# Layer 1 attention for the later latent queries moved into a new phase that runs beside the expert gathers

A Trainium2 kernel in raw Bass, reviewed for correctness before it was run.

## The reference

~~~python
import math
import jax, jax.numpy as jnp
from jax import lax
import numpy as np
D_MODEL = 1024
BATCH = 1
SEQ = 512
DEPTH = 2
GRID_W = 64
CTX_LEN = 256
EPS = 1e-6
N_HEADS = 8
N_KV_HEADS = 2
GQA_GROUP = N_HEADS // N_KV_HEADS
HEAD_DIM = 64
AXIS_DIM = HEAD_DIM // 2
ATT_W = N_HEADS * HEAD_DIM
KV_W = N_KV_HEADS * HEAD_DIM
ATT_SCALE = HEAD_DIM ** -0.5
ROPE_THETA = 10000.0
Q_BLOCK = 128
SC_W = 512
CONV_K = 3
HY_W = 512
HY_ORDER = 2
HY_BANDS = 16
HY_EMB = 1 + 2 * HY_BANDS
HY_FH = 64
HY_FAST_DECAY = 0.3
HY_SLOW_DECAY = 1.5
HY_DECAY_TARGET = 1e-2
PEER_HEADS = 8
PEER_NKEYS = 128
PEER_N = PEER_NKEYS * PEER_NKEYS
PEER_DK = 128
PEER_TOPK = 16
PEER_CHUNK = 128
Q0 = 0
K0 = Q0 + ATT_W
V0 = K0 + KV_W
SC0 = V0 + KV_W
HY0 = SC0 + 3 * SC_W
GT0 = HY0 + (HY_ORDER + 1) * HY_W
IN_W = GT0 + 3 * D_MODEL
kernel_name = 'hybrid_attn_conv_hyena_peer_dit'
def _rmsnorm(x, g):
    xf = x.astype(jnp.float32)
    y = xf * lax.rsqrt(jnp.mean(xf * xf, axis=-1, keepdims=True) + EPS)
    return (y * g.astype(jnp.float32)).astype(x.dtype)
def _dwconv3(u, w):
    up = jnp.pad(u, ((0, 0), (1, 1), (0, 0)))
    return up[:, :-2] * w[0] + up[:, 1:-1] * w[1] + up[:, 2:] * w[2]
def _axial_rope(x):
    L = x.shape[1]
    pos = jnp.arange(L, dtype=jnp.int32)
    row = (pos // GRID_W).astype(jnp.float32)
    col = (pos % GRID_W).astype(jnp.float32)
    inv = jnp.power(ROPE_THETA, -jnp.arange(0, AXIS_DIM, 2, dtype=jnp.float32) / AXIS_DIM)
    def rot(xa, p):
        ang = p[:, None] * inv[None, :]
        cos = jnp.cos(ang)[None, :, None, :]
        sin = jnp.sin(ang)[None, :, None, :]
        x1, x2 = jnp.split(xa.astype(jnp.float32), 2, axis=-1)
        return jnp.concatenate([x1 * cos - x2 * sin, x2 * cos + x1 * sin], axis=-1)
    xr, xc = jnp.split(x, 2, axis=-1)
    return jnp.concatenate([rot(xr, row), rot(xc, col)], axis=-1).astype(x.dtype)
def _attend(q, k, v):
    s = jnp.einsum('bqhgd,bkhd->bhgqk', q, k, preferred_element_type=jnp.float32) * ATT_SCALE
    p = jax.nn.softmax(s, axis=-1).astype(v.dtype)
    return jnp.einsum('bhgqk,bkhd->bqhgd', p, v)
def _latent_attention(q, k_all, v_all):
    B, S = q.shape[:2]
    nb = S // Q_BLOCK
    qb = q.reshape(B, nb, Q_BLOCK, N_KV_HEADS, GQA_GROUP, HEAD_DIM).transpose(1, 0, 2, 3, 4, 5)
    ob = lax.map(lambda qi: _attend(qi, k_all, v_all), qb)
    return ob.transpose(1, 0, 2, 3, 4, 5).reshape(B, S, ATT_W)
def _short_conv(p, w):
    bg, cg, xs = jnp.split(p, 3, axis=-1)
    return bg * _dwconv3(cg * xs, w)
def _hyena_filter_fft(L, w1, b1, f1, w2, b2, f2, w3, decay):
    t = jnp.linspace(0.0, 1.0, L, dtype=jnp.float32)[:, None]
    w = 2.0 * math.pi * jnp.arange(L, dtype=jnp.float32)[:, None] / L
    bands = jnp.linspace(1e-4, HY_BANDS - 1, HY_BANDS, dtype=jnp.float32)[None, :]
    z = jnp.concatenate([t, jnp.cos(bands * w), -jnp.sin(bands * w)], axis=-1)
    h = jnp.sin(f1.astype(jnp.float32) * (z @ w1.astype(jnp.float32) + b1.astype(jnp.float32)))
    h = jnp.sin(f2.astype(jnp.float32) * (h @ w2.astype(jnp.float32) + b2.astype(jnp.float32)))
    h = (h @ w3.astype(jnp.float32)).reshape(L, HY_ORDER, 2, HY_W)
    window = jnp.exp(-t[:, :, None] * jnp.abs(decay.astype(jnp.float32)))
    h = h * window[:, :, None, :]
    h = h / jnp.sum(jnp.abs(h), axis=(0, 2), keepdims=True)
    hf, hb = h[:, :, 0], h[:, :, 1]
    k = jnp.concatenate([hf, jnp.zeros_like(hf[:1]), hb[:0:-1]], axis=0)
    return jnp.fft.rfft(k, axis=0)
def _long_conv(u, kf, bias):
    L = u.shape[1]
    uf = u.astype(jnp.float32)
    y = jnp.fft.irfft(jnp.fft.rfft(uf, n=2 * L, axis=1) * kf[None], n=2 * L, axis=1)[:, :L]
    return (y + uf * bias.astype(jnp.float32)).astype(u.dtype)
def _hyena(p, conv_w, conv_b, kf, bias):
    u = _dwconv3(p, conv_w) + conv_b
    v, x1, x2 = jnp.split(u, HY_ORDER + 1, axis=-1)
    z = v
    for o, gate in enumerate((x1, x2)):
        z = gate * _long_conv(z, kf[:, o], bias[o])
    return z
def _merge(gate_pre, y_att, y_sc, y_hy, w_att, w_sc, w_hy, w_o):
    g_att, g_sc, g_hy = jnp.split(jax.nn.sigmoid(gate_pre), 3, axis=-1)
    m = g_att * (y_att @ w_att) + g_sc * (y_sc @ w_sc) + g_hy * (y_hy @ w_hy)
    return m @ w_o
def _peer(tok, wq, subkeys, u_tab, v_tab):
    T, D = tok.shape
    def chunk(hc):
        q = (hc @ wq).reshape(PEER_CHUNK, PEER_HEADS, 2, PEER_DK // 2)
        s = jnp.einsum('chpd,hpnd->chpn', q, subkeys, preferred_element_type=jnp.float32)
        s1, i1 = lax.top_k(s[:, :, 0], PEER_TOPK)
        s2, i2 = lax.top_k(s[:, :, 1], PEER_TOPK)
        cand = (s1[..., :, None] + s2[..., None, :]).reshape(PEER_CHUNK, PEER_HEADS, PEER_TOPK * PEER_TOPK)
        sc, ic = lax.top_k(cand, PEER_TOPK)
        e = (jnp.take_along_axis(i1, ic // PEER_TOPK, axis=-1) * PEER_NKEYS
             + jnp.take_along_axis(i2, ic % PEER_TOPK, axis=-1))
        g = jax.nn.softmax(sc, axis=-1)
        a = jax.nn.gelu(jnp.einsum('chkd,cd->chk', u_tab[e], hc, preferred_element_type=jnp.float32),
                        approximate=False)
        return jnp.einsum('chk,chkd->cd', (g * a).astype(v_tab.dtype), v_tab[e])
    out = lax.map(chunk, tok.reshape(T // PEER_CHUNK, PEER_CHUNK, D))
    return out.reshape(T, D)
def setup_inputs(seed: int = 0) -> dict:
    key = jax.random.key(seed)
    ks = list(jax.random.split(key, 40))
    cnt = [0]
    def nrm(shape, scale):
        k = ks[cnt[0]]
        cnt[0] += 1
        return jax.random.normal(k, shape, jnp.float32) * scale
    L = DEPTH
    D = D_MODEL
    dec = jnp.linspace(math.log(HY_DECAY_TARGET) / HY_SLOW_DECAY, math.log(HY_DECAY_TARGET) / HY_FAST_DECAY,
                       HY_W, dtype=jnp.float32)
    return {
        'x': nrm((BATCH, SEQ, D), 1.0),
        'c': nrm((BATCH, D), 1.0),
        'ctx': nrm((BATCH, CTX_LEN, D), 1.0),
        'c_ctx': nrm((D,), 1.0),
        'w_mod': nrm((L, D, 6 * D), D ** -0.5),
        'b_mod': nrm((L, 6 * D), 0.02),
        'g_norm1': 1.0 + nrm((L, D), 0.02),
        'g_norm2': 1.0 + nrm((L, D), 0.02),
        'w_in': nrm((L, D, IN_W), D ** -0.5),
        'q_gain': 1.0 + nrm((L, HEAD_DIM), 0.02),
        'k_gain': 1.0 + nrm((L, HEAD_DIM), 0.02),
        'sc_conv_w': nrm((L, CONV_K, SC_W), CONV_K ** -0.5),
        'hy_conv_w': nrm((L, CONV_K, (HY_ORDER + 1) * HY_W), CONV_K ** -0.5),
        'hy_conv_b': nrm((L, (HY_ORDER + 1) * HY_W), 0.02),
        'hy_w1': nrm((L, HY_EMB, HY_FH), HY_EMB ** -0.5),
        'hy_b1': nrm((L, HY_FH), 0.02),
        'hy_f1': 1.0 + nrm((L, HY_FH), 0.02),
        'hy_w2': nrm((L, HY_FH, HY_FH), HY_FH ** -0.5),
        'hy_b2': nrm((L, HY_FH), 0.02),
        'hy_f2': 1.0 + nrm((L, HY_FH), 0.02),
        'hy_w3': nrm((L, HY_FH, HY_ORDER * 2 * HY_W), HY_FH ** -0.5),
        'hy_decay': dec[None, None, :] + nrm((L, HY_ORDER, HY_W), 0.1),
        'hy_bias': nrm((L, HY_ORDER, HY_W), 1.0),
        'w_br_att': nrm((L, ATT_W, D), ATT_W ** -0.5),
        'w_br_sc': nrm((L, SC_W, D), SC_W ** -0.5),
        'w_br_hy': nrm((L, HY_W, D), HY_W ** -0.5),
        'w_out': nrm((L, D, D), D ** -0.5),
        'peer_wq': nrm((L, D, PEER_HEADS * PEER_DK), D ** -0.5),
        'peer_subkeys': nrm((L, PEER_HEADS, 2, PEER_NKEYS, PEER_DK // 2), (PEER_DK // 2) ** -0.5),
        'peer_u': nrm((L, PEER_N, D), D ** -0.5),
        'peer_v': nrm((L, PEER_N, D), PEER_HEADS ** -0.5),
        'g_final': 1.0 + nrm((D,), 0.02),
    }
def reference(x, c, ctx, c_ctx, w_mod, b_mod, g_norm1, g_norm2, w_in, q_gain, k_gain, sc_conv_w,
              hy_conv_w, hy_conv_b, hy_w1, hy_b1, hy_f1, hy_w2, hy_b2, hy_f2, hy_w3, hy_decay, hy_bias,
              w_br_att, w_br_sc, w_br_hy, w_out, peer_wq, peer_subkeys, peer_u, peer_v, g_final):
    B, S, D = x.shape
    Lc = ctx.shape[1]
    cond_lat = jax.nn.silu(c)
    cond_ctx = jax.nn.silu(c_ctx)
    for l in range(DEPTH):
        need_ctx = l < DEPTH - 1
        mod_lat = (cond_lat @ w_mod[l] + b_mod[l])[:, None, :]
        mod_ctx = cond_ctx @ w_mod[l] + b_mod[l]
        sh1, sc1, gt1, sh2, sc2, gt2 = jnp.split(mod_lat, 6, axis=-1)
        csh1, csc1, cgt1, csh2, csc2, cgt2 = jnp.split(mod_ctx, 6, axis=-1)
        hy_params = (hy_w1[l], hy_b1[l], hy_f1[l], hy_w2[l], hy_b2[l], hy_f2[l], hy_w3[l], hy_decay[l])
        h = _rmsnorm(x, g_norm1[l]) * (1.0 + sc1) + sh1
        hc = _rmsnorm(ctx, g_norm1[l]) * (1.0 + csc1) + csh1
        p = h @ w_in[l]
        q = _axial_rope(_rmsnorm(p[..., Q0:K0].reshape(B, S, N_HEADS, HEAD_DIM), q_gain[l]))
        k = _axial_rope(_rmsnorm(p[..., K0:V0].reshape(B, S, N_KV_HEADS, HEAD_DIM), k_gain[l]))
        v = p[..., V0:SC0].reshape(B, S, N_KV_HEADS, HEAD_DIM)
        if need_ctx:
            pc = hc @ w_in[l]
            kvc = pc[..., K0:SC0]
        else:
            kvc = hc @ w_in[l][:, K0:SC0]
        kc = _rmsnorm(kvc[..., :KV_W].reshape(B, Lc, N_KV_HEADS, HEAD_DIM), k_gain[l])
        vc = kvc[..., KV_W:].reshape(B, Lc, N_KV_HEADS, HEAD_DIM)
        k_all = jnp.concatenate([kc, k], axis=1)
        v_all = jnp.concatenate([vc, v], axis=1)
        y_att = _latent_attention(q, k_all, v_all)
        y_sc = _short_conv(p[..., SC0:HY0], sc_conv_w[l])
        y_hy = _hyena(p[..., HY0:GT0], hy_conv_w[l], hy_conv_b[l], _hyena_filter_fft(S, *hy_params), hy_bias[l])
        x = x + gt1 * _merge(p[..., GT0:], y_att, y_sc, y_hy, w_br_att[l], w_br_sc[l], w_br_hy[l], w_out[l])
        if need_ctx:
            qc = _rmsnorm(pc[..., Q0:K0].reshape(B, Lc, N_HEADS, HEAD_DIM), q_gain[l])
            yc_att = _attend(qc.reshape(B, Lc, N_KV_HEADS, GQA_GROUP, HEAD_DIM), kc, vc).reshape(B, Lc, ATT_W)
            yc_sc = _short_conv(pc[..., SC0:HY0], sc_conv_w[l])
            yc_hy = _hyena(pc[..., HY0:GT0], hy_conv_w[l], hy_conv_b[l], _hyena_filter_fft(Lc, *hy_params),
                           hy_bias[l])
            ctx = ctx + cgt1 * _merge(pc[..., GT0:], yc_att, yc_sc, yc_hy, w_br_att[l], w_br_sc[l], w_br_hy[l],
                                      w_out[l])
        h2 = _rmsnorm(x, g_norm2[l]) * (1.0 + sc2) + sh2
        if need_ctx:
            h2c = _rmsnorm(ctx, g_norm2[l]) * (1.0 + csc2) + csh2
            tok = jnp.concatenate([h2.reshape(B * S, D), h2c.reshape(B * Lc, D)], axis=0)
            f = _peer(tok, peer_wq[l], peer_subkeys[l], peer_u[l], peer_v[l])
            x = x + gt2 * f[:B * S].reshape(B, S, D)
            ctx = ctx + cgt2 * f[B * S:].reshape(B, Lc, D)
        else:
            f = _peer(h2.reshape(B * S, D), peer_wq[l], peer_subkeys[l], peer_u[l], peer_v[l])
            x = x + gt2 * f.reshape(B, S, D)
    return _rmsnorm(x, g_final)
_drawn_inputs = setup_inputs
def setup_inputs(seed=0):
    import zlib
    import numpy as np
    out = dict(_drawn_inputs(seed))
    spreads = {}
    factors = {'g_norm2': 2.696,
     'q_gain': 8.0,
     'k_gain': 8.0,
     'hy_b1': 3.53,
     'hy_f1': 7.195,
     'hy_b2': 3.219,
     'hy_f2': 8.0,
     'g_final': 2.873}
    for name, (base, spread) in spreads.items():
        noise = np.random.default_rng([zlib.crc32(name.encode()), seed]).standard_normal(out[name].shape)
        drawn = base * np.exp(spread * noise) if base else spread * noise
        out[name] = __import__('jax').numpy.asarray(drawn.astype(out[name].dtype))
    for name, factor in factors.items():
        out[name] = (out[name] * factor).astype(out[name].dtype)
    return out
~~~

## The kernel before

This version passed the check below.

Parts that the change does not touch are left out, as marked.

~~~python
import itertools
import math
from contextlib import ExitStack
import numpy as np
import concourse.bass as bass
from concourse import mybir
F32 = mybir.dt.float32
F32R = mybir.dt.float32r
U32 = mybir.dt.uint32
I32 = mybir.dt.int32
ALU = mybir.AluOpType
ACT = mybir.ActivationFunctionType
AX = mybir.AxisListType
P = 128
D = 1024
DEPTH = 2
L_LAT, L_CTX = 512, 256
T_ALL = L_LAT + L_CTX
KD = D // P
NT_LAT, NT_CTX = L_LAT // P, L_CTX // P
NT = NT_LAT + NT_CTX
GROUP_TILES = 2
GROUP_W = GROUP_TILES * P
GRID_W = 64
HEADS, KV_HEADS, HD = 8, 2, 64
TOP, BOTTOM = slice(0, 64), slice(64, P)
PAIRS = HEADS // 2
W_BR = 512
KB_BR = W_BR // P
EPS = 1e-6
FH = 64
BANDS = 16
EMB = 1 + 2 * BANDS
B_Q, B_K, B_V = 0, 4, 5
B_SC, B_HY, B_GATE = 6, 18, 30
N_IN = 54
SH1, SC1, GT1, SH2, SC2, GT2 = (KD * i for i in range(6))
N_MOD = 6 * KD
PH, NK, DK, TOPK = 8, 128, 64, 16
N_EXP = NK * NK
C_BMOD, C_G1, C_G2 = 0, N_MOD, N_MOD + KD
C_SCW = C_G2 + KD
C_HYW = C_SCW + 3 * KB_BR
C_HYB = C_HYW + 3 * 3 * KB_BR
C_FIL = C_HYB + 3 * KB_BR
N_COLS = C_FIL + 4
TWO_PI = 2.0 * math.pi
PI_HI = 6.28125
PI_MID = float(np.float32(np.frombuffer(np.array([np.float32(TWO_PI - PI_HI)]).view(np.uint32) & np.uint32(0xFFFFF000), np.float32)[0]))
PI_LO = TWO_PI - PI_HI - PI_MID
ROUND = 1.5 * 2.0 ** 23
# ... lines 52 to 95 left out
class Phase:
# ... lines 97 to 101 left out
    def sem(self, name):
        s = self.nc.alloc_semaphore(f"{name}_{self.tag}")
# ... lines 104 to 114 left out
class Chip:
    def __init__(self, nc, ctx, io):
        self.nc, self.io = nc, io
        self.arena_at, self.views = (nc.sbuf_base + 31) // 32 * 32, {}
        self.arena = ctx.enter_context(nc.sbuf_tensor("arena", [P, 204 * 256], F32))
        sb = lambda n, s: ctx.enter_context(nc.sbuf_tensor(n, s, F32))
# ... lines 121 to 124 left out
        self.cond4 = ctx.enter_context(nc.sbuf_tensor("cond4", [P, KD, 4], F32R))
# ... lines 126 to 130 left out
        self.psum = ctx.enter_context(nc.psum_tensor("psum", [P, 8 * 512], F32))
        self.mod_rows = [nc.dram_tensor(f"mod_rows{layer}", (2, N_MOD, P), F32).ap() for layer in range(DEPTH)]
# ... lines 133 to 311 left out
class Experts:
    SUM_LAG, FETCH = 2, 3
# ... lines 314 to 341 left out
    def sem(self, name):
        s = self.c.nc.alloc_semaphore(f"expert_{name}_{Phase.count}")
# ... lines 344 to 348 left out
    EARLY = 4
# ... lines 350 to 558 left out
class FilterMlp:
# ... lines 560 to 591 left out
    PIECES = 9
# ... lines 593 to 619 left out
def phase_mod(c, layer, lay):
    nc, io = c.nc, c.io
    HALF = KD // 2
    RAW = 7
    chunks = 6 * D // 512
    raw = c.own(24, RAW, HALF * 512)
    DEEP = 3
# ... lines 627 to 631 left out
    SQUARES = 16
    with Phase(nc) as ph:
# ... lines 634 to 661 left out
        def _(act):
# ... lines 663 to 667 left out
            for n in range(2 * chunks):
# ... lines 669 to 674 left out
                if SQUARES <= n < SQUARES + NT:
# ... lines 676 to 680 left out
                    nc.scalar.activation(junk[:, t % 2], c.xs[:, t], ACT.Square,
                                         accum_out=c.stat[:, 0, t:t + 1]).then_inc(sq, 1)
                if n == SQUARES + NT + 1:
                    act.wait_ge(ms, 1)
# ... lines 685 to 697 left out
        def _(pe):
# ... lines 699 to 724 left out
            for s in range(2):
                nc.tensor.transpose(c.psum[0:N_MOD, s * P:(s + 1) * P], c.mod[:, :, s], c.ident[:]).then_inc(mod_turned, 1)
        @ph.block.vector
        def _(dve):
# ... lines 729 to 731 left out
            split(nc, nc.vector, c.cond4[:, :, 0:2], c.cond4[:, :, 2:4], c.cond[:]).then_inc(cond_split, 1)
            nc.vector.tensor_copy(sel[0:4], c.ident[0:4, 0:2]).then_inc(cond_split, 1)
            dve.wait_ge(cond_split, 3)
            nc.vector.tensor_tensor(sel[0:4], sel[0:4], c.ident[0:4, 2:4], ALU.add).then_inc(cond_split, 1)
            for n in range(2 * chunks):
                dve.wait_ge(hi_ready, n + 1)
# ... lines 738 to 760 left out
def phase_mod_beside(c, layer, lay, share, moves):
    nc, io = c.nc, c.io
    HALF = KD // 2
    SLOTS = 6
# ... lines 765 to 767 left out
    TURNED = 3 * 512
    with Phase(nc, gathers=True) as ph:
# ... lines 770 to 819 left out
        def _(pe):
# ... lines 821 to 844 left out
            for s in range(2):
                nc.tensor.transpose(c.psum[0:N_MOD, s * P:(s + 1) * P], c.mod[:, :, s], c.ident[:]).then_inc(mod_turned, 1)
        @ph.block.vector
        def _(dve):
# ... lines 849 to 866 left out
def act_norm(c, act, tiles, sq, ms, root):
    nc, junk = c.nc, c.at(185, 2, D)
    for i, t in enumerate(tiles):
        if i >= 2:
            act.wait_ge(sq, i - 1)
        nc.scalar.activation(junk[:, i % 2], c.xs[:, t], ACT.Square, accum_out=c.stat[:, 0, i:i + 1]).then_inc(sq, 1)
    act.wait_ge(ms, 1)
    nc.scalar.activation(c.stat[:, 1, 0:len(tiles)], c.stat[:, 1, 0:len(tiles)], ACT.Sqrt).then_inc(root, 1)
# ... lines 875 to 930 left out
def phase_norm1_apart(c, tiles, s, into, xn, junk, ring_of, by_vector, share, moves=()):
# ... lines 932 to 934 left out
    with Phase(nc, gathers=share.experts is not None) as ph:
# ... lines 936 to 941 left out
        def _(sp):
            ring.load(sp, None)
            for dst, src in moves:
                sp.dma_start(dst, src).then_inc(moved, 16)
            if moves:
                sp.wait_ge(moved, 16 * len(moves))
# ... lines 948 to 955 left out
        def _(act):
            for i, t in enumerate(tiles):
                if i >= 2:
                    act.wait_ge(sq, i - 1)
                nc.scalar.activation(junk[i % 2], c.xs[:, t], ACT.Square, accum_out=c.stat[:, 0, i:i + 1]).then_inc(sq, 1)
            share.scalar(act, 0)
            act.wait_ge(ms, 1)
# ... lines 963 to 989 left out
        def _(pe):
            share.tensor(pe, 0)
            pe.wait_ge(steps, 1 + n_tiles)
            for k in range(KD):
# ... lines 994 to 999 left out
                share.tensor(pe, k + 1)
def phase_qkv(c, layer, full, lay, moves=()):
    nc, io = c.nc, c.io
    qT, kT, vN = lay.qT, lay.kT, lay.vK
# ... lines 1004 to 1007 left out
    with Phase(nc) as ph:
# ... lines 1009 to 1015 left out
        def _(sp):
            sp.dma_start(gain, io["gains"][layer:layer + 1].to_broadcast([P, 640])).then_inc(gain_in, 16)
            for dst, src in moves:
                sp.dma_start(dst, src).then_inc(moved, 16)
            if moves:
                sp.wait_ge(moved, 16 * len(moves))
# ... lines 1022 to 1056 left out
        def _(act):
# ... lines 1058 to 1064 left out
            for t in tiles:
# ... lines 1066 to 1072 left out
                act.wait_ge(ms, t + 1)
                nc.scalar.activation(ssq[:, t % 2, lo // HD:10], ssq[:, t % 2, lo // HD:10], ACT.Sqrt).then_inc(root, 1)
                if t >= 2:
                    keep(t - 2)
# ... lines 1077 to 1079 left out
        def _(dve):
            st = Steps(dve, steps)
            def means(t):
# ... lines 1083 to 1091 left out
                st.wait()
                nc.vector.tensor_scalar(ssq[:, p, h0:10], ssq[:, p, h0:10], 1.0 / HD, EPS, ALU.mult, ALU.add).then_inc(ms, 1)
            means(0)
            dve.wait_ge(gain_in, 16)
            for t in tiles:
# ... lines 1097 to 1106 left out
                    st.do(nc.vector.tensor_scalar(rr[:, p, 0:HEADS], rr[:, p, 0:HEADS], HD ** -0.5, None, ALU.mult))
                    st.wait()
                nc.vector.tensor_tensor(heads(qn[:, p]), c.psum[:, b * 512 + lo:b * 512 + hi].rearrange("p (h d) -> p h d", d=HD),
                                        rr[:, p, h0:10].unsqueeze(2).to_broadcast([P, nh, HD]), ALU.mult).then_inc(qk_read, 1)
                dve.wait_ge(qk_read, t + 1)
                if t >= 2:
                    dve.wait_ge(turned, t - 1)
                target = qn if t < NT_LAT else qr
                st.do(nc.vector.tensor_tensor(target[:, p, lo:hi], qn[:, p, lo:hi], gain[:, lo:hi], ALU.mult))
                st.wait()
                if t < NT_LAT:
                    half = lambda v, i: v.rearrange("p (g r c) -> p g r c", r=2, c=16)[:, :, i, :].rearrange(
                        "p (h a) c -> p h a c", a=2)
                    table = lambda i: c.rope[:, t, i].unsqueeze(1).to_broadcast([P, 10, 2, 16])
                    w4 = [tmp[:, i].rearrange("p (h a c) -> p h a c", a=2, c=16) for i in range(4)]
                    for i, (h, s) in enumerate(((0, 0), (1, 1), (1, 0), (0, 1))):
                        st.do(nc.vector.tensor_tensor(w4[i], half(qn[:, p], h), table(s), ALU.mult))
                    st.wait()
                    st.do(nc.vector.tensor_tensor(half(qr[:, p], 0), w4[0], w4[1], ALU.subtract))
                    st.do(nc.vector.tensor_tensor(half(qr[:, p], 1), w4[2], w4[3], ALU.add))
                    st.wait()
                nc.vector.tensor_copy(kd[:, p].rearrange("p (v r d) -> p v r d", r=2, d=HD),
                                      qr[:, p, 512:640].rearrange("p (v d) -> p v d", d=HD).unsqueeze(2).to_broadcast(
                                          [P, KV_HEADS, 2, HD])).then_inc(ready, 1)
def conv_jobs():
    jobs = []
    for j in range(KB_BR):
        jobs += [("cg", j, B_SC + KB_BR + j), ("xs", j, B_SC + 2 * KB_BR + j), ("bg", j, B_SC + j)]
    for j in range(KB_BR):
        jobs += [(q, j, B_HY + q * KB_BR + j) for q in range(3)]
    return jobs
def conv_blocks(c, layer):
    return [(c.io["w_in"][layer][b], KD) for _, _, b in conv_jobs()]
def phase_attention(c, layer, full, lay):
    nc = c.nc
    qT, kT, vN, prob, pT, yT = lay.qT, lay.kT, lay.vK, lay.prob, lay.pT, lay.yT
    nmax, rsum, rinv = (c.at(lay.soft_at + 0.25 * i, 4) for i in range(3))
    groups = [(pair, qs, range(NT)) for pair in range(PAIRS) for qs in ((0, 1), (2, 3))]
    if full:
        groups += [(pair, (4, 5), range(NT_LAT, NT)) for pair in range(PAIRS)]
    units = [(g, i) for g in range(len(groups)) for i in range(2)]
    n_units = len(units)
    pieces = [range(groups[g][2][0] // 2, NT // 2) for g, _ in units]
    turns = [sum(len(x) for x in pieces[:u]) for u in range(n_units + 1)]
    with Phase(nc) as ph:
        scored, maxed, exped, normed, turned, kept, summed, y_kept, steps = (ph.sem(s) for s in (
            "scores_ready", "max_ready", "exp_done", "probs_ready", "probs_turned", "turned_kept",
            "values_summed", "y_kept", "dve_steps"))
        ring = SplitRing(c, ph, conv_blocks(c, layer)[:0 if lay.apart else 4])
        def kv(pair):
            return 2 * pair // (HEADS // KV_HEADS)
        @ph.block.sync
        def _(sp):
            ring.load(sp, None)
        @ph.block.gpsimd
        def _(pool):
            ring.prepare(pool)
        @ph.block.tensor
        def _(pe):
            def score(u):
                g, i = units[u]
                pair, qs, keys = groups[g]
                q = slice(qs[i] * P, (qs[i] + 1) * P)
                if u >= 1:
                    pe.wait_ge(exped, 2 * u)
                for lo, hi in ((0, 512), (512, 768))[0 if keys[0] == 0 else 1:]:
                    for hh in range(2):
                        r = slice(64 * hh, 64 * hh + 64)
                        last = nc.tensor.matmul(c.psum[:, 1024 * hh + lo:1024 * hh + hi], qT[r, pair, q], kT[r, kv(pair), lo:hi],
                                                start=True, stop=True)
                        if hi == 768:
                            last.then_inc(scored, 1)
            def turn(u):
                pe.wait_ge(normed, 2 * u + 2)
                for j, piece in enumerate(pieces[u]):
                    if u >= 1:
                        pe.wait_ge(kept, turns[u - 1] + 1 + (j if len(pieces[u - 1]) == len(pieces[u]) else NT // 2 - 1))
                    for hh in range(2):
                        for i in range(2):
                            kt, at = 2 * piece + i, (4 + piece) * 512 + (2 * i + hh) * P
                            last = nc.tensor.transpose(c.psum[:, at:at + P], prob[:, 2 * (u % 2) + hh, kt * P:(kt + 1) * P], c.ident[:])
                    last.then_inc(turned, 1)
            def values(g):
                pair, _, keys = groups[g]
                pe.wait_ge(kept, turns[2 * g + 2])
                if g >= 1:
                    pe.wait_ge(y_kept, g)
                at = 7 * 512
                for i, kt in enumerate(keys):
                    for hh in range(2):
                        last = nc.tensor.matmul(c.psum[64 * hh:64 * hh + 64, at:at + 256], vN[:, kt, kv(pair) * HD:(kv(pair) + 1) * HD],
                                                pT[:, g % 2, (2 * kt + hh) * 256:(2 * kt + hh + 1) * 256], start=(i == 0), stop=(i == len(keys) - 1))
                last.then_inc(summed, 1)
            for u in range(n_units + 2):
                if u < n_units:
# ... lines 1202 to 1207 left out
        def _(dve):
            st = Steps(dve, steps)
            for u in range(n_units):
                lo = groups[units[u][0]][2][0] * P
                for hh in range(2):
                    n = 2 * u + hh
                    dve.wait_ge(scored, n + 1)
                    nc.vector.tensor_reduce(nmax[:, n % 4:n % 4 + 1], c.psum[:, 1024 * hh + lo:1024 * hh + 768],
                                            AX.X, ALU.max, negate=True).then_inc(maxed, 1)
                for hh in range(2):
                    n = 2 * u + hh
                    dve.wait_ge(exped, n + 1)
                    st.do(nc.vector.reciprocal(rinv[:, n % 4:n % 4 + 1], rsum[:, n % 4:n % 4 + 1]))
                    st.wait()
                    nc.vector.tensor_scalar(prob[:, n % 4, lo:768], prob[:, n % 4, lo:768], rinv[:, n % 4:n % 4 + 1], None,
                                            ALU.mult).then_inc(normed, 1)
        @ph.block.scalar
        def _(act):
            def keep(u):
                g, i = units[u]
                rows = pT[:, g % 2].rearrange("p (x q) -> p x q", q=256)
                if g >= 2:
                    act.wait_ge(summed, g - 1)
                for j, piece in enumerate(pieces[u]):
                    act.wait_ge(turned, turns[u] + j + 1)
# ... lines 1233 to 1235 left out
            def keep_y(g):
                pair, qs, _ = groups[g]
                at = 7 * 512
                act.wait_ge(summed, g + 1)
                nc.scalar.activation(yT[:, pair, qs[0] * P:qs[0] * P + 256], c.psum[:, at:at + 256], ACT.Copy).then_inc(y_kept, 1)
            for u in range(n_units + 3):
                if u < n_units:
                    lo = groups[units[u][0]][2][0] * P
                    for hh in range(2):
                        n = 2 * u + hh
                        act.wait_ge(maxed, n + 1)
                        if u >= 2:
                            act.wait_ge(turned, turns[u - 1])
                        nc.scalar.activation(prob[:, n % 4, lo:768], c.psum[:, 1024 * hh + lo:1024 * hh + 768], ACT.Exp,
                                             bias=nmax[:, n % 4:n % 4 + 1], accum_out=rsum[:, n % 4:n % 4 + 1]).then_inc(exped, 1)
                if 1 <= u <= n_units:
                    keep(u - 1)
                if u >= 3 and u % 2 == 0:
                    keep_y((u - 3) // 2)
def dwconv(c, st, u, src, streams, w0, w2, done):
    nc = c.nc
    for a, n in streams:
# ... lines 1258 to 1265 left out
    ins.then_inc(done, 1)
def feature_job(c, w, at, width, kt, rhs, ahead=None, after=None):
    nc = c.nc
    for lo, hi in ((0, min(512, width)), (512, width)):
# ... lines 1270 to 1280 left out
def phase_conv_branches(c, layer):
# ... lines 1282 to 1296 left out
    SLOTS = 3
    TB = 3072
    with Phase(nc) as ph:
# ... lines 1300 to 1348 left out
        def _(act):
# ... lines 1350 to 1363 left out
            for n, (kind, j, b) in enumerate(jobs):
# ... lines 1365 to 1375 left out
                elif kind != "bg":
# ... lines 1377 to 1384 left out
                    nc.scalar.activation(out, slot(n), ACT.Identity, scale=cols(C_HYW, 1, i, 3 * KB_BR),
                                         bias=c.cols[:, C_HYB + i:C_HYB + i + 1]).then_inc(a_done, 1)
                ring.round_ahead(act, n, proj)
                while rounds < len(turns) and turns[rounds] <= n - 1:
# ... lines 1389 to 1419 left out
def phase_conv_beside(c, layer, lay, share, keep_ysc, keep_x2, keep):
# ... lines 1421 to 1429 left out
    SLOTS, TB = 3, 3 * 512
    AHEAD = 3
    STORE_LAG = 4
    with Phase(nc, gathers=True) as ph:
# ... lines 1434 to 1448 left out
        def _(sp):
# ... lines 1450 to 1458 left out
            for n in range(AHEAD, len(jobs) + STORE_LAG):
                if n < len(jobs):
                    sp.wait_ge(proj, n - AHEAD + 1)
                    sp.dma_start(ring.raw[:, n % AHEAD], ring.blocks[n][0]).then_inc(ring.landed[n % AHEAD], 16)
                if n >= STORE_LAG:
                    store(n - STORE_LAG)
# ... lines 1465 to 1499 left out
        def _(act):
# ... lines 1501 to 1512 left out
            for n, (kind, j, b) in enumerate(jobs):
# ... lines 1514 to 1524 left out
                elif kind != "bg":
# ... lines 1526 to 1538 left out
                    nc.scalar.activation(out, slot(n), ACT.Identity, scale=cols(C_HYW, 1, i, 3 * KB_BR),
                                         bias=c.cols[:, C_HYB + i:C_HYB + i + 1]).then_inc(a_done, 1)
                if AHEAD <= n + AHEAD - 1 < len(jobs):
                    ring.round_one(act, n + AHEAD - 1)
# ... lines 1543 to 1587 left out
def phase_spectrum(c, layer, length, order, lay):
# ... lines 1589 to 1601 left out
    with Phase(nc) as ph:
# ... lines 1603 to 1606 left out
        def _(sp):
            sp.dma_start(w3[0:FH, :], io["hy_w3"][layer][:, order * 2 * W_BR:(order + 1) * 2 * W_BR]).then_inc(w3_in, 16)
            sp.dma_start(absdec, io["hy_decay"][layer][order:order + 1].to_broadcast([P, W_BR])).then_inc(dec_in, 16)
            sp.dma_start(bias[0:1, :], io["hy_bias"][layer][order:order + 1]).then_inc(bias_in, 16)
            if order == 0:
                sp.dma_start(tab["all"], io[f"dft{length}"]).then_inc(tab_in, 16)
        @ph.block.tensor
        def _(pe):
            def norm(t):
                pe.wait_ge(ab_d, t + 1)
                for d in range(2):
                    last = nc.tensor.matmul(c.bank(4), c.ones[:], ab[t % 2][:, d * W_BR:(d + 1) * W_BR],
                                            start=(t == 0 and d == 0), stop=(t == nt - 1 and d == 1))
                last.then_inc(normed, 1)
            c.warm_up(ph, pe, 7)
            pe.wait_ge(w3_in, 16)
# ... lines 1623 to 1699 left out
def phase_spectrum_beside(c, layer, order, lay, share, keep):
# ... lines 1701 to 1705 left out
    KEPT = 4
# ... lines 1707 to 1711 left out
    NORM = 2
# ... lines 1713 to 1960 left out
def query_blocks(c, layer):
# ... lines 1962 to 1969 left out
    GROUP = 4
# ... lines 1971 to 2054 left out
LAST_LATENTS = Later(2, 0, 152, (88, 96), 168, ((176, 180), (189, 193), (197, 132)))
CONTEXT = Later(4, 1, 168, (96, 80), 136, ((144, 148), (189, 193), (197, 132)))
N_GATES = 3 * KD
N_MERGE = 2 * N_GATES
# ... lines 2059 to 2074 left out
def phase_later_beside(c, layer, where, experts, first, last, h_kept, ys_kept):
# ... lines 2076 to 2091 left out
    MH = 2 * 2 * KD
# ... lines 2093 to 2097 left out
    with Phase(nc, gathers=True) as ph:
# ... lines 2099 to 2147 left out
        def _(pe):
# ... lines 2149 to 2165 left out
            for s, (kind, n) in enumerate(steps):
                if kind in ("gate", "value"):
# ... lines 2168 to 2175 left out
                    of = (h_high, h_low) if kind == "gate" else (y_high[g // KD % 2], y_low[g // KD % 2])
                    feature_job(c, ring.parts(n), bank(n), W, kt, of, after=lambda k: share.tensor(pe, s, k, kt)).then_inc(proj, 1)
                elif kind == "out":
                    b = n - OUT0
# ... lines 2180 to 2213 left out
        def _(act):
# ... lines 2215 to 2229 left out
            def keep_query(h):
                act.wait_ge(proj, QUERY0 + h + 1)
                if h >= 2:
                    act.wait_ge(scored, h - 1)
                nc.scalar.activation(qT[:, h % 2], c.psum[:, 512 * (h % 2):512 * (h % 2) + W], ACT.Copy).then_inc(kept, 1)
            def keep_scores(h):
                u = t0 * PH + h
                act.wait_ge(scored, h + 1)
                found = c.psum[:, 1024:2048].rearrange("p (b x n) -> p b x n", b=2, n=NK)[:, :, 0:GROUP_TILES]
                nc.scalar.activation(experts.scores[:, u:u + PH + 1:PH].rearrange("p t (b n) -> p b t n", b=2), found,
                                     ACT.Copy).then_inc(score_kept, 1)
            for s, (kind, n) in enumerate(steps):
# ... lines 2242 to 2264 left out
                if kind == "norm" and n == 0:
                    act.wait_ge(x_added, KD)
                    for j, t in enumerate(tiles):
                        if j:
                            act.wait_ge(sq, j)
                        nc.scalar.activation(junk, c.xs[:, t], ACT.Square, accum_out=c.stat[:, 0, j:j + 1]).then_inc(sq, 1)
                if kind == "norm" and n == 1:
                    act.wait_ge(ms, 1)
# ... lines 2273 to 2291 left out
        def _(dve):
            def gate(g):
# ... lines 2294 to 2304 left out
                if br:
                    dve.wait_ge(gated, g + 1)
                    nc.vector.tensor_tensor(mT[:, i], mT[:, i], dst, ALU.add).then_inc(merged if br == 2 else m_added, 1)
            def split_y(br):
                dve.wait_ge(y_rounded, br + 1)
# ... lines 2310 to 2320 left out
            for s, (kind, n) in enumerate(steps):
# ... lines 2322 to 2345 left out
                if kind == "norm" and n in (2, 3):
                    j = n - 2
                    if j == 0:
                        dve.wait_ge(root, 1)
                        nc.vector.reciprocal(c.stat[:, 0, 0:GROUP_TILES], c.stat[:, 1, 0:GROUP_TILES]).then_inc(rinv, 1)
                        dve.wait_ge(rinv, 1)
                        dve.wait_ge(rows_in, 32)
                    h2 = experts.h2N[:, t0 + j]
# ... lines 2354 to 2362 left out
class First:
    RING = ((48, 52), (56, 60), (64, 68), (72, 76), (116, 120), (124, 128))
    ROWS, JUNK, QUERY, KEYS = (104, 108), 112, 132, 201
    def __init__(self, c, lay):
        W = slice(0, GROUP_W)
# ... lines 2368 to 2378 left out
def phase_first(c, layer, at, experts, stores):
    nc, io = c.nc, c.io
    W = GROUP_W
# ... lines 2382 to 2388 left out
    ROUND_AHEAD = 4
# ... lines 2390 to 2393 left out
    with Phase(nc, gathers=True) as ph:
# ... lines 2395 to 2409 left out
        def _(sp):
# ... lines 2411 to 2414 left out
            for dst, src in stores:
                sp.dma_start(dst, src).then_inc(stored, 16)
            for n in range(ring.slots, len(blocks)):
                ring.load(sp, n, proj)
            sp.wait_ge(proj, OUT0)
            sp.wait_ge(stored, 16 * len(stores))
            for dst, base in ((row_a, SC2), (row_b, SH2)):
                sp.dma_start(dst, spread_row(c, layer, base, 0)).then_inc(rows_in, 16)
            for h in range(query_ring.slots):
                query_ring.load(sp, h, None)
# ... lines 2425 to 2431 left out
            for h in range(3, PH):
                sp.wait_ge(scored, h - 2)
                load_keys(h)
            sp.wait_ge(gate_in, 16)
        @ph.block.gpsimd
        def _(pool):
            for n in range(len(blocks)):
                ring.split(pool, n)
            for h in range(PH):
                query_ring.split(pool, h)
            pool.wait_ge(stored, 16 * len(stores))
            pool.wait_ge(proj, QUERY0)
            experts.start_gpsimd(pool)
        @ph.block.tensor
        def _(pe):
# ... lines 2447 to 2452 left out
            def score(h):
# ... lines 2454 to 2457 left out
                for j in tiles:
                    for half, rows in enumerate((TOP, BOTTOM)):
                        to = 1024 + 512 * half + j * NK
                        last = nc.tensor.matmul(c.psum[:, to:to + NK], qT[rows, h % 2, j * P:(j + 1) * P],
                                                keys[rows, h % 3, half * NK:(half + 1) * NK], start=True, stop=True)
                last.then_inc(scored, 1)
            c.warm_up(ph, pe, 14)
            for n in range(N_MERGE):
# ... lines 2466 to 2501 left out
        def _(act):
# ... lines 2503 to 2512 left out
            def keep_scores(h):
                act.wait_ge(scored, h + 1)
                found = c.psum[:, 1024:2048].rearrange("p (b x n) -> p b x n", b=2, n=NK)[:, :, 0:GROUP_TILES]
                nc.scalar.activation(experts.scores[:, h:h + PH + 1:PH].rearrange("p t (b n) -> p b t n", b=2), found,
# ... lines 2517 to 2545 left out
            act.wait_ge(x_added, KD)
            act.wait_ge(stored, 16 * len(stores))
            for j in tiles:
                if j:
                    act.wait_ge(sq, j)
                nc.scalar.activation(junk, c.xs[:, j], ACT.Square, accum_out=c.stat[:, 0, j:j + 1]).then_inc(sq, 1)
            act.wait_ge(ms, 1)
            nc.scalar.activation(c.stat[:, 1, 0:GROUP_TILES], c.stat[:, 1, 0:GROUP_TILES], ACT.Sqrt).then_inc(root, 1)
# ... lines 2554 to 2558 left out
            for h in range(PH):
                act.wait_ge(proj, QUERY0 + h + 1)
                if h >= 2:
                    act.wait_ge(scored, h - 1)
                nc.scalar.activation(qT[:, h % 2], c.psum[:, 512 * (h % 2):512 * (h % 2) + W], ACT.Copy).then_inc(kept, 1)
                if h:
                    keep_scores(h - 1)
# ... lines 2566 to 2570 left out
        def _(dve):
            def gate(g):
# ... lines 2573 to 2583 left out
                if br:
                    dve.wait_ge(gated, g + 1)
                    nc.vector.tensor_tensor(mT[:, i], mT[:, i], dst, ALU.add).then_inc(merged if br == 2 else m_added, 1)
            def split_y(br):
                dve.wait_ge(y_rounded, br + 1)
# ... lines 2589 to 2598 left out
            for g in range(N_GATES):
                gate(g)
                if g in (3, 7):
                    split_y(1 if g == 3 else 2)
                if g >= 2 * KD + 3:
                    split_m(g - 2 * KD - 3)
            for i in range(KD - 3, KD):
                split_m(i)
            for b in range(KD):
                x = c.xs[:, 0:GROUP_TILES, b * P:(b + 1) * P]
                dve.wait_ge(turned, b + 1)
                nc.vector.tensor_tensor(x, x, c.psum[:, bank(b) + 256:bank(b) + 512].rearrange("p (t q) -> p t q", t=GROUP_TILES),
                                        ALU.add).then_inc(x_added, 1)
            dve.wait_ge(sq, GROUP_TILES)
            nc.vector.tensor_scalar(c.stat[:, 1, 0:GROUP_TILES], c.stat[:, 0, 0:GROUP_TILES], 1.0 / D, EPS, ALU.mult,
                                    ALU.add).then_inc(ms, 1)
            dve.wait_ge(root, 1)
            nc.vector.reciprocal(c.stat[:, 0, 0:GROUP_TILES], c.stat[:, 1, 0:GROUP_TILES]).then_inc(rinv, 1)
            dve.wait_ge(rinv, 1)
            dve.wait_ge(rows_in, 32)
            dve.wait_ge(stored, 16 * len(stores))
            for j in tiles:
                h2 = experts.h2N[:, j]
                nc.vector.scalar_tensor_tensor(out=h2, in0=c.xs[:, j], scalar=c.stat[:, 0, j:j + 1], in1=row_a,
                                               op0=ALU.mult, op1=ALU.mult).then_inc(norm_scaled, 1)
                dve.wait_ge(norm_scaled, j + 1)
                nc.vector.tensor_tensor(h2, h2, row_b, ALU.add).then_inc(ready, 1)
            for j in tiles:
                dve.wait_ge(h2_kept, j + 1)
                split(nc, nc.vector, h2_high[:, :, j * P:(j + 1) * P], h2_low[:, :, j * P:(j + 1) * P],
                      turned_at(j)).then_inc(h2_split, 1)
            dve.wait_ge(score_kept, 1)
            experts.start_vector(dve)
def phase_final(c, out):
    nc, io = c.nc, c.io
    tiles = list(range(NT_LAT))
    gain, y = c.at(136, D), c.at(140, NT_LAT, D)
    with Phase(nc) as ph:
        sq, ms, root, steps = norm_sems(ph)
        gain_in, ready, stored = (ph.sem(s) for s in ("gain_landed", "rows_ready", "rows_stored"))
        @ph.block.scalar
        def _(act):
            act_norm(c, act, tiles, sq, ms, root)
        @ph.block.vector
        def _(dve):
            st = Steps(dve, steps)
            dve_norm(c, dve, st, tiles, sq, ms, root)
            dve.wait_ge(gain_in, 16)
            for t in tiles:
                nc.vector.scalar_tensor_tensor(out=y[:, t], in0=c.xs[:, t], scalar=c.stat[:, 0, t:t + 1], in1=gain,
                                               op0=ALU.mult, op1=ALU.mult).then_inc(ready, 1)
        @ph.block.sync
        def _(sp):
            sp.dma_start(gain, io["g_final"].to_broadcast([P, D])).then_inc(gain_in, 16)
            for t in tiles:
                sp.wait_ge(ready, t + 1)
                sp.dma_start(out[t * P:(t + 1) * P, :], y[:, t]).then_inc(stored, 16)
            sp.wait_ge(stored, 16 * NT_LAT)
def first_stages_beside(c, layer, lay, experts, at):
    nc, io = c.nc, c.io
    keep_x = nc.dram_tensor("keep_x", (P, NT_LAT, D), F32).ap()
    keep_ysc, keep_x2 = (nc.dram_tensor(f"keep_{x}", (P, KB_BR, L_LAT), F32).ap() for x in ("ysc", "x2"))
    keep_h = nc.dram_tensor("keep_h", (P, KD, L_LAT), F32).ap()
    spectra = [nc.dram_tensor(f"keep_spectrum{i}", (P, 2 * NT_LAT + 1, W_BR), F32).ap() for i in range(2)]
    x_lat, h_high = c.xs[:, 0:NT_LAT], lay.hT_high.bitcast(F32)
    marks = list(itertools.accumulate((at, 36, 40, 40, 10, 74, 10, 18)))
    shares = [Share(experts, a, b, n) for a, b, n in zip(marks, marks[1:], (24, 13, 13, KD + 1, 24))]
# ... lines 2666 to 2680 left out
                      [c.at(at, D) for at in (112, 116)], lambda ph: qkv_ring(c, ph, layer), (4, 5), Share(),
                      [(h_high, keep_h), (lay.ys[1], keep_ysc)])
    return [(x_lat, keep_x)]
def build(nc, io, out):
    with ExitStack() as ctx:
        c = Chip(nc, ctx, io)
        phase_load(c)
        lay = Mixing(c, apart=False)
        phase_mod(c, 0, lay)
        phase_norm1(c, 0)
        phase_qkv(c, 0, True, lay)
        phase_attention(c, 0, True, lay)
        phase_conv_branches(c, 0)
        for length in (L_LAT, L_CTX):
            for order in range(2):
                phase_spectrum(c, 0, length, order, lay)
                phase_long_conv(c, length, order, lay, Share())
        later = slice(GROUP_W, T_ALL)
        h_kept = nc.dram_tensor("later_h0", (P, KD, T_ALL - GROUP_W), F32).ap()
        ys_kept = [nc.dram_tensor(f"later_y0_{br}", (P, KB_BR, T_ALL - GROUP_W), F32).ap() for br in range(3)]
        experts = Experts(c, 0, range(NT), (4, 4, 4, 4, 4, 4))
        phase_first(c, 0, First(c, lay), experts,
                    [(h_kept, c.hT[:, :, later])] + [(ys_kept[br], lay.ys[br][:, :, later]) for br in range(3)])
        of = lambda a, i: [x[:, :, i * GROUP_W:(i + 1) * GROUP_W] for x in a]
        group = GROUP_TILES * experts.per_tile
        phase_later_beside(c, 0, LAST_LATENTS, experts, 0, group - 20, of([h_kept], 0), of(ys_kept, 0))
        phase_experts(c, experts, group + 4)
        phase_later_beside(c, 0, CONTEXT, experts, group + 4, 2 * group - 20, of([h_kept], 1), of(ys_kept, 1))
        latents = NT_LAT * experts.per_tile + 8
        phase_experts(c, experts, latents, [(experts.gates[:, 1], spread_row(c, 0, GT2, 1))])
        lay = Mixing(c, apart=True)
        moves = first_stages_beside(c, 1, lay, experts, latents)
        phase_qkv(c, 1, False, lay, moves)
        phase_attention(c, 1, False, lay)
        later = slice(GROUP_W, L_LAT)
        h_kept = [nc.dram_tensor(f"later_h1_{x}", (P, KD, L_LAT - GROUP_W), F32).ap() for x in ("high", "low")]
        ys_kept = [nc.dram_tensor(f"later_y1_{br}", (P, KB_BR, L_LAT - GROUP_W), F32).ap() for br in range(3)]
        experts = Experts(c, 1, range(NT_LAT), (4, 4, 0, 4))
        phase_first(c, 1, First(c, lay), experts,
                    [(kept, h.bitcast(F32)[:, :, later]) for kept, h in zip(h_kept, (lay.hT_high, lay.hT_low))]
                    + [(ys_kept[br], lay.ys[br][:, :, later]) for br in range(3)])
        phase_later_beside(c, 1, LAST_LATENTS, experts, 0, group - 20, h_kept, ys_kept)
        phase_experts(c, experts, experts.n_all)
        experts.free()
        phase_final(c, out)
def blocks(w):
    n_l, k, n = w.shape
    return np.ascontiguousarray(w.reshape(n_l, k // P, P, n // P, P).transpose(0, 3, 2, 1, 4))
def mod_blocks(w):
    w = w.reshape(w.shape[0], 2, KD // 2, P, -1, 512)
    return np.ascontiguousarray(w.transpose(0, 4, 1, 3, 2, 5)).reshape(w.shape[0], -1, P, KD // 2 * 512)
def columns(v):
    v = v.reshape(v.shape[0], -1, P)
    return v.transpose(0, 2, 1)
def layouts(a):
    a = {k: np.asarray(v) for k, v in a.items()}
    n_l = DEPTH
    tok = lambda v: np.ascontiguousarray(v.reshape(-1, P, D).transpose(1, 0, 2))
    fil = np.zeros((n_l, P, 4), np.float32)
    for i, k in enumerate(("hy_b1", "hy_f1", "hy_b2", "hy_f2")):
        fil[:, :FH, i] = a[k]
    keys = np.zeros((n_l, 2, DK, PH, 2, NK), np.float32)
    for p in range(2):
        keys[:, p, :, :, p, :] = a["peer_subkeys"][:, :, p].transpose(0, 3, 1, 2)
    out = {
        "x": tok(a["x"]), "ctx": tok(a["ctx"]),
        "cond": np.ascontiguousarray(np.stack([a["c"].reshape(KD, P).T, a["c_ctx"].reshape(KD, P).T], axis=2)),
        "rope": rope_table().reshape(P, NT_LAT, 2, 2, 16), "consts": shape_constants(),
        "cols": np.ascontiguousarray(np.concatenate(
            [columns(a["b_mod"]), columns(a["g_norm1"]), columns(a["g_norm2"]), columns(a["sc_conv_w"]),
             columns(a["hy_conv_w"]), columns(a["hy_conv_b"]), fil], axis=2)),
        "w_mod": mod_blocks(a["w_mod"]), "w_in": blocks(a["w_in"]), "w_out": blocks(a["w_out"]),
        "w_br": np.concatenate([blocks(a[k]) for k in ("w_br_att", "w_br_sc", "w_br_hy")], axis=1),
        "wq": blocks(a["peer_wq"]),
        "keys": keys.reshape(n_l, P, PH, 2 * NK),
# ... lines 2756 to 2766 left out
def kernel(**inputs):
# ... lines 2768 to 2771 left out
    for name, a in layouts(inputs).items():
        arrays[f"in_{name}"] = a
        io[name] = nc.dram_tensor(f"in_{name}", a.shape, mybir.dt.from_np(a.dtype), kind="ExternalInput").ap()
    io["uv"] = [io.pop(f"uv{layer}") for layer in range(DEPTH)]
    out = nc.dram_tensor("out", (L_LAT, D), F32, kind="ExternalOutput").ap()
# ... lines 2777 to 2780 left out
~~~

## The change

In layer 1 only the first two query tiles are needed before the expert gathers can start. The change limits `phase_attention` to those tiles and stores the later queries, all keys and all values to DRAM. A new `phase_attention_beside` loads them back and computes the other two tiles' attention while expert units 0 to 76 run through a `Share`. It writes the result to `ys_kept[0]`, and `phase_later_beside` then covers units 76 to `group - 20`.

~~~diff
--- before.py
+++ after.py
@@ -1136,13 +1136,16 @@
         jobs += [(q, j, B_HY + q * KB_BR + j) for q in range(3)]
     return jobs
 def conv_blocks(c, layer):
     return [(c.io["w_in"][layer][b], KD) for _, _, b in conv_jobs()]
-def phase_attention(c, layer, full, lay):
+def attention_kept(nc, layer, width):
+    return [nc.dram_tensor(f"later_{name}{layer}", (P, *shape), F32).ap()
+            for name, shape in (("q", (PAIRS, width)), ("k", (KV_HEADS, T_ALL)), ("v", (NT, P)))]
+def phase_attention(c, layer, full, lay, stores=()):
     nc = c.nc
     qT, kT, vN, prob, pT, yT = lay.qT, lay.kT, lay.vK, lay.prob, lay.pT, lay.yT
     nmax, rsum, rinv = (c.at(lay.soft_at + 0.25 * i, 4) for i in range(3))
-    groups = [(pair, qs, range(NT)) for pair in range(PAIRS) for qs in ((0, 1), (2, 3))]
+    groups = [(pair, qs, range(NT)) for pair in range(PAIRS) for qs in (((0, 1), (2, 3)) if full else ((0, 1),))]
     if full:
         groups += [(pair, (4, 5), range(NT_LAT, NT)) for pair in range(PAIRS)]
     units = [(g, i) for g in range(len(groups)) for i in range(2)]
     n_units = len(units)
@@ -1152,13 +1155,18 @@
         scored, maxed, exped, normed, turned, kept, summed, y_kept, steps = (ph.sem(s) for s in (
             "scores_ready", "max_ready", "exp_done", "probs_ready", "probs_turned", "turned_kept",
             "values_summed", "y_kept", "dve_steps"))
         ring = SplitRing(c, ph, conv_blocks(c, layer)[:0 if lay.apart else 4])
+        stored = ph.sem("later_stored")
         def kv(pair):
             return 2 * pair // (HEADS // KV_HEADS)
         @ph.block.sync
         def _(sp):
             ring.load(sp, None)
+            for dst, src in stores:
+                sp.dma_start(dst, src).then_inc(stored, 16)
+            if stores:
+                sp.wait_ge(stored, 16 * len(stores))
         @ph.block.gpsimd
         def _(pool):
             ring.prepare(pool)
         @ph.block.tensor
@@ -2628,8 +2636,119 @@
                 split(nc, nc.vector, h2_high[:, :, j * P:(j + 1) * P], h2_low[:, :, j * P:(j + 1) * P],
                       turned_at(j)).then_inc(h2_split, 1)
             dve.wait_ge(score_kept, 1)
             experts.start_vector(dve)
+def phase_attention_beside(c, n_keys, experts, first, last, kept, y_kept):
+    nc = c.nc
+    W, n_units = GROUP_W, 2 * HEADS
+    kT, vK, qT, yT = c.at(168, KV_HEADS, T_ALL), c.at(174, NT, P), c.at(177, PAIRS, W), c.at(96, PAIRS, W)
+    prob, pT = [c.at(at, T_ALL) for at in (124, 132)], c.at(189, 2, NT, W)
+    nmax, rsum, rinv = (c.at(181 + 0.25 * i, 4) for i in range(3))
+    width, skip = n_keys * P, (NT - n_keys) * P
+    pieces = [range(0, min(4, n_keys))] + ([range(4, n_keys)] if n_keys > 4 else [])
+    each = len(pieces)
+    LEAD, EACH, TAIL = 4, 4, 12
+    n_steps = LEAD + EACH * n_units + TAIL
+    share = Share(experts, first, last, steps=n_steps)
+    with Phase(nc, gathers=True) as ph:
+        q_in, k_in, v_in, scored, maxed, exped, inverted, normed, turned, turned_kept, summed, y_done, stored = (ph.sem(x) for x in (
+            "q_landed", "k_landed", "v_landed", "scores_ready", "max_ready", "exp_done", "sums_inverted", "probs_ready",
+            "probs_turned", "turned_kept", "values_summed", "y_kept", "y_stored"))
+        def unit(i, lag):
+            u, left = divmod(i - LEAD - lag, EACH)
+            return u if left == 0 and 0 <= u < n_units else None
+        def head(i, lag):
+            u = unit(i, lag)
+            return u // 2 if u is not None and u % 2 else None
+        def kv(u):
+            return 2 * (u // 4) // (HEADS // KV_HEADS)
+        def rows(u):
+            return (TOP, BOTTOM)[u // 2 % 2]
+        @ph.block.sync
+        def _(sp):
+            q_kept, k_kept, v_kept = kept
+            for dst, src, landed in ((qT, q_kept, q_in), (kT[:, :, 0:width], k_kept[:, :, skip:], k_in),
+                                     (vK[:, 0:n_keys], v_kept[:, NT - n_keys:], v_in)):
+                sp.dma_start(dst, src).then_inc(landed, 16)
+            sp.wait_ge(y_done, HEADS)
+            sp.dma_start(y_kept, yT).then_inc(stored, 16)
+            sp.wait_ge(stored, 16)
+        @ph.block.gpsimd
+        def _(pool):
+            for i in range(n_steps):
+                share.gpsimd(pool, i)
+        @ph.block.tensor
+        def _(pe):
+            for i in range(n_steps):
+                share.tensor(pe, i)
+                if (u := unit(i, 0)) is not None:
+                    if u == 0:
+                        pe.wait_ge(q_in, 16)
+                        pe.wait_ge(k_in, 16)
+                    else:
+                        pe.wait_ge(exped, u)
+                    q = slice(u % 2 * P, (u % 2 + 1) * P)
+                    for lo, hi in ((0, min(512, width)), (512, width)):
+                        if hi > lo:
+                            last = nc.tensor.matmul(c.psum[:, lo:hi], qT[rows(u), u // 4, q], kT[rows(u), kv(u), lo:hi],
+                                                    start=True, stop=True)
+                    last.then_inc(scored, 1)
+                if (u := unit(i, 5)) is not None:
+                    pe.wait_ge(normed, u + 1)
+                    if u:
+                        pe.wait_ge(turned_kept, each * u)
+                    if each == 2 and u >= 2:
+                        pe.wait_ge(y_done, u // 2)
+                    for j, piece in enumerate(pieces):
+                        for x, kt in enumerate(piece):
+                            at = (2 + j) * 512 + x * P
+                            last = nc.tensor.transpose(c.psum[:, at:at + P], prob[u % 2][:, kt * P:(kt + 1) * P], c.ident[:])
+                        last.then_inc(turned, 1)
+                if (h := head(i, 7)) is not None:
+                    pe.wait_ge(turned_kept, each * (2 * h + 2))
+                    if h == 0:
+                        pe.wait_ge(v_in, 16)
+                    else:
+                        pe.wait_ge(y_done, h)
+                    for kt in range(n_keys):
+                        last = nc.tensor.matmul(c.psum[rows(2 * h), 1536:1536 + W], vK[:, kt, kv(2 * h) * HD:(kv(2 * h) + 1) * HD],
+                                                pT[:, h % 2, kt], start=(kt == 0), stop=(kt == n_keys - 1))
+                    last.then_inc(summed, 1)
+        @ph.block.vector
+        def _(dve):
+            for i in range(n_steps):
+                share.vector(dve, i)
+                if (u := unit(i, 3)) is not None:
+                    dve.wait_ge(scored, u + 1)
+                    nc.vector.tensor_reduce(nmax[:, u % 4:u % 4 + 1], c.psum[:, 0:width], AX.X, ALU.max, negate=True).then_inc(maxed, 1)
+                if (u := unit(i, 5)) is not None:
+                    dve.wait_ge(exped, u + 1)
+                    nc.vector.reciprocal(rinv[:, u % 4:u % 4 + 1], rsum[:, u % 4:u % 4 + 1]).then_inc(inverted, 1)
+                    dve.wait_ge(inverted, u + 1)
+                    nc.vector.tensor_scalar(prob[u % 2][:, 0:width], prob[u % 2][:, 0:width], rinv[:, u % 4:u % 4 + 1], None,
+                                            ALU.mult).then_inc(normed, 1)
+        @ph.block.scalar
+        def _(act):
+            for i in range(n_steps):
+                share.scalar(act, i)
+                if (u := unit(i, 4)) is not None:
+                    act.wait_ge(maxed, u + 1)
+                    if u >= 2:
+                        act.wait_ge(turned, each * (u - 1))
+                    nc.scalar.activation(prob[u % 2][:, 0:width], c.psum[:, 0:width], ACT.Exp, bias=nmax[:, u % 4:u % 4 + 1],
+                                         accum_out=rsum[:, u % 4:u % 4 + 1]).then_inc(exped, 1)
+                if (u := unit(i, 8)) is not None:
+                    h, q = u // 2, slice(u % 2 * P, (u % 2 + 1) * P)
+                    if h >= 2:
+                        act.wait_ge(summed, h - 1)
+                    for j, piece in enumerate(pieces):
+                        act.wait_ge(turned, each * u + j + 1)
+                        nc.scalar.activation(pT[:, h % 2, piece[0]:piece[-1] + 1, q],
+                                             c.psum[:, (2 + j) * 512:(2 + j) * 512 + len(piece) * P].rearrange("p (x q) -> p x q", q=P),
+                                             ACT.Copy).then_inc(turned_kept, 1)
+                if (h := head(i, 10)) is not None:
+                    act.wait_ge(summed, h + 1)
+                    nc.scalar.activation(yT[rows(2 * h), h // 2], c.psum[rows(2 * h), 1536:1536 + W], ACT.Copy).then_inc(y_done, 1)
 def phase_final(c, out):
     nc, io = c.nc, c.io
     tiles = list(range(NT_LAT))
     gain, y = c.at(136, D), c.at(140, NT_LAT, D)
@@ -2710,17 +2829,19 @@
         phase_experts(c, experts, latents, [(experts.gates[:, 1], spread_row(c, 0, GT2, 1))])
         lay = Mixing(c, apart=True)
         moves = first_stages_beside(c, 1, lay, experts, latents)
         phase_qkv(c, 1, False, lay, moves)
-        phase_attention(c, 1, False, lay)
         later = slice(GROUP_W, L_LAT)
+        att_kept = attention_kept(nc, 1, L_LAT - GROUP_W)
+        phase_attention(c, 1, False, lay, list(zip(att_kept, (lay.qT[:, :, later], lay.kT, lay.vK))))
         h_kept = [nc.dram_tensor(f"later_h1_{x}", (P, KD, L_LAT - GROUP_W), F32).ap() for x in ("high", "low")]
         ys_kept = [nc.dram_tensor(f"later_y1_{br}", (P, KB_BR, L_LAT - GROUP_W), F32).ap() for br in range(3)]
         experts = Experts(c, 1, range(NT_LAT), (4, 4, 0, 4))
         phase_first(c, 1, First(c, lay), experts,
                     [(kept, h.bitcast(F32)[:, :, later]) for kept, h in zip(h_kept, (lay.hT_high, lay.hT_low))]
-                    + [(ys_kept[br], lay.ys[br][:, :, later]) for br in range(3)])
-        phase_later_beside(c, 1, LAST_LATENTS, experts, 0, group - 20, h_kept, ys_kept)
+                    + [(ys_kept[br], lay.ys[br][:, :, later]) for br in (1, 2)])
+        phase_attention_beside(c, NT, experts, 0, 76, att_kept, ys_kept[0])
+        phase_later_beside(c, 1, LAST_LATENTS, experts, 76, group - 20, h_kept, ys_kept)
         phase_experts(c, experts, experts.n_all)
         experts.free()
         phase_final(c, out)
 def blocks(w):
~~~

## The check

The check is the build for the chip, then a run in the instruction-level simulator with its race detector on. The run must end, and the outputs must be finite and agree with the reference within bounds. The ways it can end:

A. it passes
B. a data race: two accesses to the same memory (SBUF, PSUM or DRAM) that nothing orders, a PSUM bank conflict among them
C. a semaphore race: a wait that different increments can meet, or an increment or clear that is not ordered with a wait and can change what the wait sees
D. deadlock or hang: instructions wait on each other for ever, whether the build finds the cycle, the simulator stops, or the run times out
E. NaN or inf turns up in an output or on the way
F. wrong values: finite, but they differ from the reference by more than the check allows
G. a read of memory that was never written or still holds another tile's data, or an access out of bounds
H. the build refuses the kernel: no space, an operand or instruction that the hardware rules do not allow, or a check of the builder such as low-precision accumulation
I. the chip stops the program with an error

## The review, before the run

**Shortened `phase_attention`.** With `full=False` there are 4 groups and 8 units.
- `keep_y` fires at u = 4, 6, 8, 10 within `range(n_units + 3)`, so all four groups are copied.
- Layer 0 keeps its old list.
- `phase_first` takes columns 0:256 of `ys[0]` and no longer stores the unwritten half.

**DRAM round trip.**
- Source and destination shapes agree: q is (P,4,256), k is (P,2,768), v is (P,6,128).
- The sync engine waits for all 48 counts of `stored` before the phase ends.
- The loads use three separate semaphores. q and k are waited for at u = 0, v at h = 0.
- `yT` is complete after 8 heads. It is stored after `sp.wait_ge(y_done, HEADS)`, and that store is waited for too.

**Indices.** Unit u is head u//2, pair u//4, row half u//2 % 2 and query tile u % 2. `kv(u)` matches the old formula. Keys exist in both row halves because of `kd`'s r=2 copy.

**PSUM banks 0 and 1 (scores).** The tensor engine writes, `maxed` follows the reduce, `exped` follows the exponential, and the next score waits `exped >= u`. No two engines overlap there.

**PSUM banks 2 and 3.** Transposes fill bank 2 and columns 1536:1792 of bank 3. The value sums use those same columns of bank 3, so this is the tightest reuse.
- Transposes of u wait `turned_kept >= 2u`.
- Values of h wait `turned_kept >= 2(2h+2)`, so both units have been copied out.
- Transposes of u = 2h+2 wait `y_done >= h+1`, so the sum has been copied out.
- u = 2h+1 needs only h, which is already met.

The bank-and-quadrant rule of the Trainium skill's PSUM page therefore holds. The value sum opens with `start` at kt = 0. The other visible beside-phases also keep to banks 0-3, which suggests the experts hold 4-7.

**SBUF slots inside the phase.**
- `prob[u%2]`: the exponential waits `turned >= 2(u-1)`, which is unit u-2 finished.
- `pT[h%2]`: the copy waits `summed >= h-1`, which is head h-2.
- `nmax`, `rsum` and `rinv` have four slots. Reuse four units later is ordered through `exped`, `normed` and `turned`.
- `inverted` covers the vector engine's own read after write.

**Step counts.** The last event is head 7's copy at step 4+10+60 = 74, and `n_steps` is 80. No trip is lost.

**Deadlock.**
- Consumers trail the tensor engine by three steps: scores 0 to max 3, turn 5 to keep 8, values 7 to y 10.
- The tensor engine runs one step ahead of the scalar engine in two places. Values at lag 7 need the keep at lag 8. The next head's turn, at relative step 8h+13, needs the y copy at 8h+14.
- Neither wait closes a cycle among the attention instructions. At 8h+12 the scalar engine needs only `maxed` for u=2h+2 and the transposes of 2h+1, both issued earlier.
- One way to a cycle would be for `share.scalar(i+1)` to depend on `share.tensor(i+1)`. With `SUM_LAG` 2 and 76 units over 80 steps this is unlikely, but `Share` is not shown.

**SBUF map.**
- kT is 168-174, vK 174-177, qT 177-181, the statistics 181-181.75.
- pT is 189-201, yT 96-100, and the second prob 132-135.
- All of these fall in addresses that `LAST_LATENTS` names for the next phase, going by the sizes its fields imply.
- Only `prob[0]` at 124-127 is outside them. `First.RING` used 124 and is spent by then, but the experts' own buffers are not visible.

**Numerics and dtypes.** The formula is the same as before. The max is negated into the bias, sums are inverted in fp32, and all six key tiles are used. The sync-engine copies should involve no cast if the stored views are float32.

**Least trusted places.** The 124 KiB slot against the experts' hidden buffers, and the two one-step-ahead waits against `Share`.

Chances: A 76, B 5, C 1, D 7, E 1, F 4, G 3, H 3, I 0.

Forecast: A

## The result

The version passed the check. It also gave the right result on a Trainium2 chip.

## Which parts matter

Each of these was run through the same check:

- the change without its part at lines 1161 to 1161 (from `@ph.block.gpsimd`) of the kernel before: produced NaN or inf ("NonfiniteError: later_q1 has 131072 nan elements, 100%")

## Why

**The round trip through DRAM decides the numbers.** `phase_attention` now stores `lay.qT[:, :, later]`, `lay.kT` and `lay.vK`, and the new phase loads them back. One run bears on this. The change without its insertion before `@ph.block.gpsimd` (the loop over `stores` and its wait) stopped with "NonfiniteError: later_q1 has 131072 nan elements, 100%". That is 128 x 4 x 256, the whole q tensor and the first one the new phase loads. So the tensors in `kept` get their data from that loop.

With the loop in place, `sp.wait_ge(stored, 16 * len(stores))` waits for all 48 counts. The stores only read `qT`, `kT` and `vK`, as do the visible score and value matmuls, so they need no order between themselves. Dropping only the wait was not run. It could let later code reuse the SBUF addresses or load the DRAM tensors while a store is in flight, if nothing in `Phase` holds it.

**Bank 3 has two uses.** Transposes for key tiles 4 and 5 go to columns 1536:1792, and the value sums use the same columns.
- Values of head h wait `turned_kept >= 4h + 4`, so both units of that head have been copied out.
- The next head's transposes, u = 2h+2, wait `y_done >= u // 2`, which is h+1, so the sum has been copied out.
- All six value matmuls of a head are issued in one trip of the tensor engine. No transpose can fall inside that group, and `start=(kt == 0)` opens it.

Without the wait under `if each == 2 and u >= 2:` the tensor engine could write bank 3 while the scalar engine copies the sum. This was not run.

**Score banks 0 and 1 pass from engine to engine.** The reduce waits `scored >= u + 1`, the exponential waits `maxed >= u + 1`, and the next score waits `exped >= u`.

**Slots are freed by counts.** The exponential into `prob[u % 2]` waits `turned >= 2(u - 1)`, so unit u-2 has been transposed. The copy into `pT[:, h % 2]` waits `summed >= h - 1`, so head h-2 has been summed. Both counts are also implied by earlier waits of the scalar engine: its copy of unit u-2 waits for that unit's last transposes, and its `y_done` copy of head h-2 waits `summed >= h - 1`. These two waits therefore restate an order that already holds.

**The tensor engine runs one step ahead in two places.** Leaving out `LEAD`, values of head h stand at step 8h+11 and wait for a scalar copy at 8h+12. Transposes of u = 2h+2 stand at 8h+13 and wait for the `y_done` copy at 8h+14. At 8h+12 the scalar engine needs `maxed` for u = 2h+2, whose reduce stands at 8h+11 and whose score stands at 8h+8. It also needs the transposes of 2h+1, at 8h+9. The tensor engine's part of that lies earlier in its own order, and the copy at 8h+14 needs `summed` from the values at 8h+11, so the attention waits alone form no cycle.

**The stored list of `phase_first` shrank with the work.** `ys[0]` now holds only columns 0:256 in layer 1. The later columns reach `ys_kept[0]` through `sp.dma_start(y_kept, yT)`, after `y_done` has reached 8.

**What the evidence does not settle.** Three things rest on lines left out above: `Share`'s waits inside the one-step-ahead trips, the experts' SBUF and PSUM addresses against `prob[0]` at 124, and what ends a `Phase`. The passing run shows that this combination ended with no race reported. It does not show the margin.

## On a chip

A simulator pass leaves real timing open: the PSUM page of the Trainium skill says that two engines on one bank and quadrant raise an error and can return wrong data, and bank 3 is shared by transposes, value sums and two kinds of scalar copy. Here a Trainium2 run also gave the right result, which agrees with the waits in the code. Nothing shown says how many runs were made.

## The review in hindsight

The forecast was right. The deciding step was the work on bank 3, which named it "the tightest reuse" and matched each reuse to a count: `turned_kept` before the value sums and `y_done` before the next head's transposes. It also followed the two places where the tensor engine waits for a scalar step that comes one later, and showed from the step numbers that the attention waits alone close no cycle.

The 48-count check on `stored` covered the part whose removal was later run and gave NaN.

One step was argued loosely. "With `SUM_LAG` 2 and 76 units over 80 steps this is unlikely" does not follow from visible code, because `Share`'s waits are left out. The run ended, so no such cycle arose here, and the review said openly that `Share` is not shown. It also did not say that each head's value matmuls are issued in one trip, which is what keeps transposes out of the accumulation group in bank 3.

## What to carry to other kernels

When work moves to a later phase through DRAM, check that each kept tensor has a store as well as a load, with matching slices and a wait for the full count. In the run without the stores here, the kept q tensor was 100% NaN. Where two uses share a PSUM bank, find a wait for each direction of the handover, since engines that collide there raise an error and can return wrong data.
